# A change to a kernel

A Trainium2 kernel in Tile. Each change is traced through the code before it is run; then its result is given, and at the end why.

## The inputs

From the reference program:

~~~python
D_MODEL = 1024
BATCH = 1
SEQ = 512
DEPTH = 2
DEC_BATCH = 1
DEC_SEQ = 256
PAST_LEN = 128
A_GROUPS = ((128, 1), (512, 4), (2048, 16))
A_HEADS = 8
A_HEAD_DIM = 64
A_WIDTH = A_HEADS * A_HEAD_DIM
A_QKV_W = len(A_GROUPS) * A_WIDTH
B_HEADS = 4
B_DK = 128
B_DV = 256
B_KW = B_HEADS * B_DK
B_VW = B_HEADS * B_DV
B_GATE_RANK = 16
B_GATE_TAU = 16.0
B_CHUNK = 64
D_FF = 4 * D_MODEL
EPS = 1e-6
NEG = -1e30
IN_SPLITS = [A_QKV_W, A_QKV_W, A_QKV_W,
             B_KW, B_KW, B_VW, B_VW,
             B_GATE_RANK, B_GATE_RANK,
             D_MODEL, D_MODEL]
IN_COLS = int(sum(IN_SPLITS))
IN_SPLIT_POINTS = [int(c) for c in np.cumsum(IN_SPLITS)[:-1]]
kernel_name = "hybrid_dilated_gla_encoder"
_drawn_inputs = setup_inputs
def setup_inputs(seed: int = 0) -> dict:
    key = jax.random.key(seed)
    ks = jax.random.split(key, 16)
    f32 = jnp.float32
    def nrm(k, shape, scale):
        return jax.random.normal(k, shape, f32) * scale
    return {
        "x_prompt": nrm(ks[0], (BATCH, SEQ, D_MODEL), 1.0),
        "x_sample": nrm(ks[1], (DEC_BATCH, DEC_SEQ, D_MODEL), 1.0),
        "norm_mix_g": 1.0 + nrm(ks[2], (DEPTH, D_MODEL), 0.02),
        "w_in": nrm(ks[3], (DEPTH, D_MODEL, IN_COLS), D_MODEL ** -0.5),
        "gla_w_gate_fwd": nrm(ks[4], (DEPTH, B_GATE_RANK, B_KW), B_GATE_RANK ** -0.5),
        "gla_b_gate_fwd": nrm(ks[5], (DEPTH, B_KW), 0.1),
        "gla_w_gate_bwd": nrm(ks[6], (DEPTH, B_GATE_RANK, B_KW), B_GATE_RANK ** -0.5),
        "gla_b_gate_bwd": nrm(ks[7], (DEPTH, B_KW), 0.1),
        "gla_norm_g": 1.0 + nrm(ks[8], (DEPTH, B_DV), 0.02),
        "w_branch_a": nrm(ks[9], (DEPTH, A_WIDTH, D_MODEL), A_WIDTH ** -0.5),
        "w_branch_b": nrm(ks[10], (DEPTH, B_VW, D_MODEL), B_VW ** -0.5),
        "w_out": nrm(ks[11], (DEPTH, D_MODEL, D_MODEL), D_MODEL ** -0.5),
        "norm_ffn_g": 1.0 + nrm(ks[12], (DEPTH, D_MODEL), 0.02),
        "w_ff1": nrm(ks[13], (DEPTH, D_MODEL, D_FF), D_MODEL ** -0.5),
        "w_ff2": nrm(ks[14], (DEPTH, D_FF, D_MODEL), D_FF ** -0.5),
        "final_norm_g": 1.0 + nrm(ks[15], (D_MODEL,), 0.02),
    }
def setup_inputs(seed=0):
    import zlib
    import numpy as np
    out = dict(_drawn_inputs(seed))
    spreads = {}
    factors = {'norm_mix_g': 2.862,
     'gla_b_gate_fwd': 3.953,
     'gla_b_gate_bwd': 4.224,
     'gla_norm_g': 6.832,
     'final_norm_g': 8.11,
     'norm_ffn_g': 8.0}
    for name, (base, spread) in spreads.items():
        noise = np.random.default_rng([zlib.crc32(name.encode()), seed]).standard_normal(out[name].shape)
        drawn = base * np.exp(spread * noise) if base else spread * noise
        out[name] = __import__('jax').numpy.asarray(drawn.astype(out[name].dtype))
    for name, factor in factors.items():
        out[name] = (out[name] * factor).astype(out[name].dtype)
    return out
~~~

## The kernel

This version passes the check below. Parts that the changes do not touch are left out, as marked.

~~~python
from contextlib import ExitStack
import numpy as np
import concourse.bass as bass
import concourse.tile as tile
from concourse import mybir
from concourse._compat import with_exitstack
F32 = mybir.dt.float32
F32R = mybir.dt.float32r
U8 = mybir.dt.uint8
AF = mybir.ActivationFunctionType
ALU = mybir.AluOpType
DM = 1024
SEQ = 512
DEC = 256
T = SEQ + DEC
DEPTH = 2
EPS = 1e-6
BIG = 1e30
NT = T // 128
NK = DM // 128
C_VA = 3072
C_QB = 4608
C_KB = 5120
C_VB = 5632
C_RB = 6656
C_GL = 7680
# ... lines 27 to 52 stand in the diff
    mats[:, 0:128] = (le - (s <= 63)) / 16
    mats[:, 128:256] = le / 16
    mats[:, 256:384] = (ge - (s >= 64)) / 16
    mats[:, 384:512] = ge / 16
    mats[:, 512:640] = (s > c) / 16.0
    mats[:, 640:768] = (s < c) / 16.0
# ... lines 59 to 65 stand in the diff
    PS = bass.MemoryType.PSUM
# ... lines 67 to 75 stand in the diff
    def b3(name, dt=F32, shape=(128, T)):
# ... lines 77 to 82 stand in the diff
        return pmx.tile(list(shape), F32, tag="pm", name=name)
    def sub(out, x, hi):
        nc.vector.tensor_tensor(out, x, hi.bitcast(F32), op=ALU.subtract)
    mats = b3("mats0", shape=(128, 512))
    mats1 = b3("mats1")
    nc.sync.dma_start(out=mats, in_=a["mats"][:, 0:512])
    nc.sync.dma_start(out=mats1, in_=a["mats"][:, 512:1280])
    cumT = cst.tile([128, 2, 256], F32R, name="cumT")
    nc.vector.tensor_copy(cumT.rearrange("p a b -> p (a b)"), mats)
    cumD = cst.tile([128, 2, 128], F32R, name="cumD")
    nc.vector.tensor_copy(cumD.rearrange("p a b -> p (a b)"), mats1[:, 0:256])
    ident = cst.tile([128, 128], F32, name="ident")
    nc.vector.tensor_copy(ident, mats1[:, 256:384])
    ones = cst.tile([128, 128], F32, name="ones")
    nc.vector.tensor_copy(ones, mats1[:, 384:512])
    mask = cst.tile([128, 256], U8, name="mask")
    nc.vector.tensor_copy(mask, mats1[:, 512:768])
    gmix = cst.tile([128, DEPTH, NK], F32, name="gmix")
    gffn = cst.tile([128, DEPTH, NK], F32, name="gffn")
# ... lines 102 to 115 stand in the diff
        c = 0
        for src, n in parts:
            nc.sync.dma_start(out=raw[:, :, c:c + n], in_=src.rearrange("(k p) c -> p k c", p=128))
            c += n
        hi = wsp.tile([128, nk, nco], F32R, tag="w", name="whi")
        lo = wsp.tile([128, nk, nco], F32R, tag="w", name="wlo")
        nc.scalar.copy(hi, raw)
        sub(lo, raw, hi)
# ... lines 124 to 164 stand in the diff
        def __init__(self):
            self.acc = {t0: b3("nacc", shape=(128, n)) for t0, n in SPLITS}
        def add(self, k, xt, t0, n):
            if k == 0:
                nc.scalar.activation(self.acc[t0], xt[:, t0:t0 + n], AF.Square)
                return
            sq = b3("sq", shape=(128, n))
            nc.scalar.activation(sq, xt[:, t0:t0 + n], AF.Square)
            nc.vector.tensor_tensor(self.acc[t0], self.acc[t0], sq, op=ALU.add)
        def rstd(self, t0, n):
            ss = pm("ss")
            nc.tensor.matmul(ss[:, :n], ones, self.acc[t0], start=True, stop=True)
            v = b3("nv", shape=(128, n))
            nc.vector.tensor_scalar(v, ss[:, :n], 1.0 / DM, EPS, op0=ALU.mult, op1=ALU.add)
            r = b3("nr", shape=(128, n))
            inv_sqrt(v, r, b3("nt", shape=(128, n)))
            return r
    def inv_sqrt(v, r, t):
        nc.scalar.activation(t, v, AF.Ln)
        nc.scalar.activation(r, t, AF.Exp, scale=-0.5)
        nc.vector.tensor_tensor(t, r, r, op=ALU.mult)
# ... lines 186 to 224 stand in the diff
                    if g == 0:
# ... lines 226 to 246 stand in the diff
        v1, v2 = b3("v1", shape=(128, NT, 128)), b3("v2", shape=(128, NT, 128))
        vd = v_dram
        for vt, t0, n in ((vsA, 0, SEQ), (vsB, SEQ, DEC)):
            nb = n // 128
            nc.sync.dma_start(out=vt[0:64, 0, :], in_=vd[t0:t0 + 64, c:c + 128])
            nc.sync.dma_start(out=vt[:, 1:nb, :],
                              in_=vd[t0 + 64:t0 + n - 64, c:c + 128].rearrange("(b p) c -> p b c", p=128))
            nc.sync.dma_start(out=vt[0:64, nb, :], in_=vd[t0 + n - 64:t0 + n, c:c + 128])
        for g, vt in ((1, v1), (2, v2)):
            cg = g * 512 + c
            nc.sync.dma_start(out=vt[:, 0:4, :], in_=vd[0:SEQ, cg:cg + 128].rearrange("(i r) c -> i r c", r=4))
            src = vd[SEQ:T, cg:cg + 128].rearrange("(i t r) c -> r i t c", t=2, r=2)
            for rr in range(2):
# ... lines 260 to 269 stand in the diff
                hi = 192 if b in (3, 5) else 256
            c0, kx = (lo, 128), (128 - lo, hi - 128)
            pt = pm("pt", (128, 2, 2, 128))
            for hh in range(2):
                pb = slice(hh * 64, hh * 64 + 64)
                if kind == 0:
                    k0 = b * 128 - 64
                    nc.tensor.matmul(sp[:, hh, lo:hi], q[0][pb, b * 128:(b + 1) * 128], k[0][pb, k0 + lo:k0 + hi],
                                     start=True, stop=True)
                else:
# ... lines 280 to 294 stand in the diff
            ptm, ptx = s1("ptm", shape=(128, 2, 128)), s1("ptx", shape=(128, 2, 128))
            nc.scalar.copy(ptm[0:kx[0]], pt[0:kx[0], 0])
            nc.vector.tensor_copy(ptx[0:kx[1]], pt[0:kx[1], 1])
            op = pm("op", (128, 2, 64))
            for hh in range(2):
                hc = slice(hh * 64, hh * 64 + 64)
                if kind == 0:
                    vs, bl = (vsA, b) if b < 4 else (vsB, b - 4)
                    vm, vx = vs[0:kx[0], bl, hc], vs[0:kx[1], bl + 1, hc]
                else:
# ... lines 305 to 321 stand in the diff
            unit(0, b)
        on = b3("on", shape=(128, NT, 128))
        sn = st("sn", (128, NT, 4))
        odn = o_dram[:, p].rearrange("(b p) c -> p b c", p=128)
        nc.sync.dma_start(out=on, in_=odn[:, :, 0:128])
        nc.sync.dma_start(out=sn, in_=odn[:, :, 128:132])
        m = st("cm", (128, NT, 2))
        nc.vector.tensor_tensor(m, s0[:, 0], sn[:, :, 0:2], op=ALU.min)
        e = st("ce", (128, 2, NT, 2))
        nc.vector.tensor_tensor(e[:, 0], m, s0[:, 0], op=ALU.subtract)
        nc.vector.tensor_tensor(e[:, 1], m, sn[:, :, 0:2], op=ALU.subtract)
# ... lines 333 to 338 left out
        for i, t in ((0, o0), (1, on)):
            nc.vector.tensor_tensor(e[:, i], e[:, i], m, op=ALU.mult)
            tv = t.rearrange("p b (h c) -> p (b h) c", h=2)
            ev = e[:, i].rearrange("p b (h o) -> p (b h) o", o=1)
            nc.vector.tensor_tensor(tv, tv, ev.to_broadcast([128, 2 * NT, 64]), op=ALU.mult)
        nc.vector.tensor_tensor(o0, o0, on, op=ALU.add)
        mt = b3("mt")
        for t0, n in SPLITS:
            tp = pm("tp")
            for j in range(n // 128):
                nc.tensor.transpose(tp[:, j * 128:(j + 1) * 128], o0[:, t0 // 128 + j, :], ident)
            nc.vector.tensor_copy(mt[:, t0:t0 + n], tp[:, :n])
# ... lines 351 to 398 stand in the diff
            for j in range(n // 128):
# ... lines 400 to 429 stand in the diff
                nc.scalar.activation(eq, cp[:, :, 0:128], AF.Exp)
                nc.scalar.activation(ek, cp[:, :, 0:128], AF.Exp, scale=-1.0)
# ... lines 432 to 439 stand in the diff
                qh, ql = s1("qh", F32R, (128, 2, 128)), s1("ql", F32R, (128, 2, 128))
                nc.scalar.copy(qh, eb)
                sub(ql, eb, qh)
# ... lines 443 to 448 stand in the diff
            ah, al = s1("ah", F32R, (128, 2, 128)), s1("al", F32R, (128, 2, 128))
            nc.scalar.copy(ah, am)
            sub(al, am, ah)
            for j in range(2):
                att[b + j] = ah[:, j, :], al[:, j, :]
        def vv(b):
# ... lines 455 to 478 stand in the diff
            op = pm("go", (128, 256))
            mm = list(passes(*att[b], *vv(b)))
            for d in range(2):
                if (d, b) in state:
                    mm += passes(*qi[d, b], *state[d, b])
            for i, (x, y) in enumerate(mm):
                nc.tensor.matmul(op, x, y, start=(i == 0), stop=(i == len(mm) - 1))
            o = s1("o")
            nc.vector.tensor_copy(o, op)
# ... lines 488 to 493 stand in the diff
        mt = [b3("mbt") for _ in range(2)]
        for b in range(0, NT, 2):
            tp = pm("tp", (128, 2, 2, 128))
            for j in range(2):
                i, jj = divmod(b + j, 3)
                o = os[b + j]
                nc.vector.scalar_tensor_tensor(o, o, r[:, b + j:b + j + 1], gt[i][:, jj, :], op0=ALU.mult, op1=ALU.mult)
                for f in range(2):
                    nc.tensor.transpose(tp[:, f, j, :], o[:, f * 128:(f + 1) * 128], ident)
            for f in range(2):
                dst = mt[f][:, b * 128:(b + 2) * 128]
# ... lines 505 to 508 left out
    xT = [b3("xT") for _ in range(NK)]
    norm = Norm()
    xin = [(a["x_prompt"].rearrange("o s d -> (o s) d"), 0, SEQ), (a["x_sample"].rearrange("o s d -> (o s) d"), SEQ, DEC)]
    for src, t0, n in xin:
        rows = []
        for j in range(n // 128):
            for half in range(2):
                t = b3("xin", shape=(128, 512))
                nc.sync.dma_start(out=t, in_=src[j * 128:(j + 1) * 128, half * 512:(half + 1) * 512])
                rows.append(t)
        for k in range(NK):
            tp = pm("tp")
            for j in range(n // 128):
# ... lines 522 to 592 stand in the diff
            nc.sync.dma_start(out=t, in_=x_dram[k * 128:(k + 1) * 128, :])
            xT.append(t)
        norm = Norm()
        def evac(k, t0, n, acc, xT=xT, norm=norm):
# ... lines 597 to 632 stand in the diff
        nc.sync.dma_start(out=gfin[i], in_=a["final_norm_g"].rearrange("(o d) -> o d", o=1)[:, i * 512:(i + 1) * 512].to_broadcast([128, 512]))
    fs = st("fs", (128, NT, 2))
    for b in range(NT):
        xs = []
        for i in range(2):
            tp = pm("tp")
            for k in range(4):
                nc.tensor.transpose(tp[:, k * 128:(k + 1) * 128], xT[4 * i + k][:, b * 128:(b + 1) * 128], ident)
            xt = b3("xt", shape=(128, 512))
            nc.vector.tensor_copy(xt, tp)
# ... lines 643 to 649 left out
        dst = (y_prompt.rearrange("o s d -> (o s) d"), b) if b < 4 else (y_sample.rearrange("o s d -> (o s) d"), b - 4)
# ... lines 651 to 656 left out
def kernel(**inputs):
# ... lines 658 to 666 left out
    y_prompt = nc.dram_tensor("y_prompt", (1, SEQ, DM), F32, kind="ExternalOutput").ap()
    y_sample = nc.dram_tensor("y_sample", (1, DEC, DM), F32, kind="ExternalOutput").ap()
# ... lines 669 to 672 left out
~~~

## The check

Each version is built for the chip and then run in the instruction-level simulator with its race detector on. The run must end, and the outputs must be finite and agree with the reference within bounds. A version can fail by a data race, a semaphore race, a deadlock, NaN or inf, wrong values, a read of memory that it has not written, or a refusal by the build. The simulator fills memory that was never written with NaN and refuses most reads of bytes that still belong to an earlier tile. Tile gives a tile its slot at its first write; tiles of one tag take their slots in the order in which the code first writes them, while other ready work may be reordered; a deadlock over slots is found when the kernel is built.

## Change 1, to the kernel above

~~~diff
--- before.py
+++ after.py
@@ -27,26 +27,28 @@
 C_GA = 7712
 C_GB = 8736
 SPLITS = ((0, SEQ), (SEQ, DEC))
-VW = 1536 + 32
-VSL = VW // 4
+V_SLICES = tuple((i * 264, min(264, 1568 - i * 264)) for i in range(6))
+SLOPES = np.exp2(np.float32(-8.0) * np.arange(1, 25, dtype=np.float32) / np.float32(24)).astype(np.float32)
 def shape_constants():
     p = np.arange(128)
     f32 = np.float32
-    slopes = np.exp2(f32(-8.0) * np.arange(1, 25, dtype=f32) / f32(24)).astype(f32)
-    def bias(dist, ok, slope):
-        return np.where(ok, slope * dist.astype(f32), f32(BIG)).astype(f32)
-    out = np.empty((4, 128, 2, 3, 256), f32)
+    def bias(dist, ok):
+        return np.where(ok, dist, BIG).astype(f32)
     d0 = np.abs(np.arange(256)[None, :] - 64 - p[:, None])
     dp = np.abs(p[None, :] - p[:, None])
     same = (p[None, :] % 4) == (p[:, None] % 4)
     half = (p[None, :] // 64) == (p[:, None] // 64)
+    ratio = 2.0 ** (-8 / 3)
+    out = np.empty((128, 3, 256), f32)
+    out[:, 0] = bias(d0, d0 <= 64)
+    out[:, 1, :128] = bias(4 * dp, dp <= 64)
+    out[:, 1, 128:] = bias(4 * dp * ratio, same)
+    out[:, 2, :128] = bias(4 * dp, half)
+    out[:, 2, 128:] = bias(4 * dp * ratio, half & same)
+    qs = np.empty((128, 4, 2), f32)
     for h in range(8):
-        o = out[h // 2, :, h % 2]
-        o[:, 0] = bias(d0, d0 <= 64, slopes[h])
-        o[:, 1, :128] = bias(4 * dp, dp <= 64, slopes[8 + h])
-        o[:, 1, 128:] = bias(4 * dp, same, slopes[16 + h])
-        o[:, 2, :128] = bias(4 * dp, half, slopes[8 + h])
-        o[:, 2, 128:] = bias(4 * dp, half & same, slopes[16 + h])
+        for g in range(2):
+            qs[h % 2 * 64:h % 2 * 64 + 64, h // 2, g] = -0.125 / SLOPES[g * 8 + h]
     s, c = p[:, None], p[None, :]
     le, ge = (s <= c).astype(f32), (s >= c).astype(f32)
     mats = np.zeros((128, 1280), f32)
@@ -59,7 +61,7 @@
     mats[:, 768:896] = np.eye(128)
     mats[:, 896:1024] = 1.0
     mats[:, 1024:1152] = mats[:, 1152:1280] = s > c
-    return {"alibi": out, "mats": mats}
+    return {"alibi": out, "qscale": qs, "mats": mats}
 @with_exitstack
 def encoder(ctx: ExitStack, tc: tile.TileContext, a, y_prompt, y_sample):
     nc = tc.nc
@@ -67,9 +69,10 @@
     cst = ctx.enter_context(tc.tile_pool(name="cst", bufs=1))
     big = ctx.enter_context(tc.tile_pool(name="big", bufs=37))
     wraw = ctx.enter_context(tc.tile_pool(name="wraw", bufs=2))
-    wsp = ctx.enter_context(tc.tile_pool(name="wsp", bufs=8))
-    stp = ctx.enter_context(tc.tile_pool(name="stp", bufs=4))
+    wsp = ctx.enter_context(tc.tile_pool(name="wsp", bufs=6))
+    stp = ctx.enter_context(tc.tile_pool(name="stp", bufs=2))
     pac = ctx.enter_context(tc.tile_pool(name="pac", bufs=3, space=PS))
+    oht = ctx.enter_context(tc.tile_pool(name="oht", bufs=4))
     pmx = ctx.enter_context(tc.tile_pool(name="pmx", bufs=5, space=PS))
     drm = ctx.enter_context(tc.tile_pool(name="drm", bufs=1, space=bass.MemoryType.DRAM))
     scope = {}
@@ -77,6 +80,8 @@
         return big.tile(list(shape), dt, tag="b3", name=name)
     def s1(name, dt=F32, shape=(128, 256)):
         return scope["s1"].tile(list(shape), dt, tag="s1", name=name)
+    def k2(name, dt):
+        return scope["k2"].tile([128, 2, 256], dt, tag="k2", name=name)
     def st(name, shape):
         return stp.tile(list(shape), F32, tag=name, name=name)
     def pm(name, shape=(128, 512)):
@@ -102,14 +107,17 @@
     for l in range(DEPTH):
         nc.sync.dma_start(out=gmix[:, l, :], in_=a["norm_mix_g"][l].rearrange("(k p) -> p k", p=128))
         nc.sync.dma_start(out=gffn[:, l, :], in_=a["norm_ffn_g"][l].rearrange("(k p) -> p k", p=128))
-    glT = cst.tile([33, T], F32, name="glT")
-    nc.vector.memset(glT[32:33, :], 1.0)
-    wgate = cst.tile([33, 4, 256], F32, name="wgate")
-    nc.vector.memset(wgate, 0.0)
+    qsc = cst.tile([128, 4, 2], F32, name="qsc")
+    nc.sync.dma_start(out=qsc, in_=a["qscale"])
+    dist = cst.tile([128, 3, 256], F32, name="dist")
+    nc.sync.dma_start(out=dist, in_=a["alibi"])
+    glT = cst.tile([98, T], F32R, name="glT")
+    wgate = cst.tile([98, 1024], F32R, name="wgate")
     v_dram = drm.tile([T, 1536], F32, name="v_dram")
     o_dram = drm.tile([T, 4, 132], F32, name="o_dram")
     x_dram = drm.tile([DM, T], F32, name="x_dram")
     ma_dram = drm.tile([512, T], F32, name="ma_dram")
+    la_dram = drm.tile([T, 1024], F32, name="la_dram")
     mb_dram = drm.tile([DM, T], F32, name="mb_dram")
     def wunit(parts, nk, nco):
         raw = wraw.tile([128, nk, nco], F32, tag="raw", name="raw")
@@ -124,41 +132,47 @@
         return hi, lo
     def passes(hi, lo, xh, xl):
         return ((hi, xh), (hi, xl), (lo, xh))
-    def feat_units(w, c0, nkt):
-        return [wunit([(w[k * 128:(k + 4) * 128, c0:c0 + 256], 256)], 4, 256) for k in range(0, nkt, 4)]
-    def feat_mm(units, ci, x, t0, n):
+    def feat_mm(unit, ci, x, t0, n):
+        hi, lo = unit
         acc = pac.tile([128, 512], F32, tag="acc", name="acc")
-        nkt = 4 * len(units)
+        nkt = len(x)
         for k in range(nkt):
-            hi, lo = units[k // 4]
             xh, xl = x[k]
             for j, (wt, xt) in enumerate(passes(hi, lo, xh, xl)):
                 nc.tensor.matmul(
-                    acc[:, :n], wt[:, k % 4, ci * 128:(ci + 1) * 128], xt[:, t0:t0 + n],
+                    acc[:, :n], wt[:, k, ci * 128:(ci + 1) * 128], xt[:, t0:t0 + n],
                     start=(k == 0 and j == 0), stop=(k == nkt - 1 and j == 2))
         return acc
-    def feat_dense(w, c0, x, evac, ncol=256):
-        units = feat_units(w, c0, len(x))
-        for ci in range(ncol // 128):
+    def feat_units(w, c0, ncol, nkt):
+        step = 1024 // nkt
+        return [(c0 + u * step, wunit([(w[:nkt * 128, c0 + u * step:c0 + (u + 1) * step], step)], nkt, step))
+                for u in range(ncol // step)]
+    def feat_dense(w, c0, x, evac, ncol=128, stagger=0, between=None):
+        nkt = len(x)
+        per = 8 // nkt
+        tiles = ncol // 128
+        head = tiles - stagger
+        for i in range(0, head, per):
+            (_, u), = feat_units(w, c0 + i * 128, per * 128, nkt)
+            for ci in range(per):
+                for t0, n in SPLITS:
+                    evac(i + ci, t0, n, feat_mm(u, ci, x, t0, n))
+        if stagger:
+            units = [u for _, u in feat_units(w, c0 + head * 128, stagger * 128, nkt)]
             for t0, n in SPLITS:
-                evac(ci, t0, n, feat_mm(units, ci, x, t0, n))
-    def feat_dense_staggered(w, x, evac):
-        for g in range(3):
-            feat_dense(w, g * 256, x, lambda ci, t0, n, acc, g=g: evac(2 * g + ci, t0, n, acc))
-        units = feat_units(w, 768, len(x))
-        for t0, n in SPLITS:
-            for ci in range(2):
-                evac(6 + ci, t0, n, feat_mm(units, ci, x, t0, n))
+                for i, u in enumerate(units):
+                    evac(head + i, t0, n, feat_mm(u, 0, x, t0, n))
+                between(t0, n)
     def tok_dense(parts_of, nco, x, evac):
-        units = [wunit(parts_of(u), 2, nco) for u in range(4)]
+        units = [wunit(parts_of(u), 4, nco) for u in range(2)]
         for b in range(NT):
             acc = pac.tile([128, 512], F32, tag="acc", name="acc")
             for k in range(NK):
-                hi, lo = units[k // 2]
+                hi, lo = units[k // 4]
                 xh, xl = x[k]
                 for j, (wt, xt) in enumerate(passes(hi, lo, xh, xl)):
                     nc.tensor.matmul(
-                        acc[:, :nco], xt[:, b * 128:(b + 1) * 128], wt[:, k % 2, :],
+                        acc[:, :nco], xt[:, b * 128:(b + 1) * 128], wt[:, k % 4, :],
                         start=(k == 0 and j == 0), stop=(k == NK - 1 and j == 2))
             evac(b, acc)
     class Norm:
@@ -186,39 +200,38 @@
         nc.vector.tensor_tensor(t, t, v, op=ALU.mult)
         nc.vector.tensor_scalar(t, t, -0.5, 1.5, op0=ALU.mult, op1=ALU.add)
         nc.vector.tensor_tensor(r, r, t, op=ALU.mult)
-    def normed(xT, norm, g):
-        h = [(b3("hh", F32R), b3("hl", F32R)) for _ in range(NK)]
-        for t0, n in SPLITS:
+    class Normed:
+        def __init__(self):
+            self.h = [(b3("hh", F32R), b3("hl", F32R)) for _ in range(NK)]
+        def part(self, xT, norm, g, t0, n):
             r = norm.rstd(t0, n)
             for k in range(NK):
                 t = b3("ht", shape=(128, n))
                 nc.vector.scalar_tensor_tensor(t, xT[k][:, t0:t0 + n], g[:, k:k + 1], r, op0=ALU.mult, op1=ALU.mult)
-                nc.scalar.copy(h[k][0][:, t0:t0 + n], t)
-                sub(h[k][1][:, t0:t0 + n], t, h[k][0][:, t0:t0 + n])
-        return h
-    def split_from(dram, k):
+                hh, hl = (x[:, t0:t0 + n] for x in self.h[k])
+                nc.scalar.copy(hh, t)
+                sub(hl, t, hh)
+    def split_from(dram, k, alloc_hi, alloc_lo):
         x = b3("spl")
         nc.sync.dma_start(out=x, in_=dram[k * 128:(k + 1) * 128, :])
-        hi, lo = b3("sph", F32R), b3("spl2", F32R)
+        hi, lo = alloc_hi("sph", F32R), alloc_lo("spl2", F32R)
         nc.scalar.copy(hi, x)
         sub(lo, x, hi)
         return hi, lo
-    def by_class(ap, lo, n):
-        return ap.rearrange("p (i r) -> p r i", r=4)
     def put_classes(put, dst, acc, t0, n):
         if t0 == 0:
             put(dst[:, :SEQ].rearrange("p (r i) -> p r i", r=4), acc[:, :n].rearrange("p (i r) -> p r i", r=4))
         else:
             put(dst[:, SEQ:].rearrange("p (r i) -> p r i", r=4), acc[:, :n].rearrange("p (i r) -> p r i", r=4))
-    def attention_pair(p, w_in, h, later):
+    def attention_pair(p, w_in, h):
         q, k = [], []
         for g in range(3):
             for which, lst in ((0, q), (1, k)):
                 dst = b3("qk")
                 lst.append(dst)
-                def put(o, i, which=which):
+                def put(o, i, which=which, g=g):
                     if which == 0:
-                        nc.vector.tensor_scalar(o, i, -0.125, None, op0=ALU.mult)
+                        nc.vector.tensor_scalar(o, i, qsc[:, p, min(g, 1):min(g, 1) + 1], None, op0=ALU.mult)
                     else:
                         nc.scalar.copy(o, i)
                 def evac(ci, t0, n, acc, g=g, dst=dst, put=put):
@@ -226,21 +239,7 @@
                         put(dst[:, t0:t0 + n], acc[:, :n])
                     else:
                         put_classes(put, dst, acc, t0, n)
-                c0 = which * 1536 + g * 512 + p * 128
-                units = [wunit([(w_in[:, c0:c0 + 128], 128)], 8, 128)]
-                for t0, n in SPLITS:
-                    acc = pac.tile([128, 512], F32, tag="acc", name="acc")
-                    hi, lo = units[0]
-                    for kk in range(NK):
-                        xh, xl = h[kk]
-                        for j, (wt, xt) in enumerate(passes(hi, lo, xh, xl)):
-                            nc.tensor.matmul(
-                                acc[:, :n], wt[:, kk, :], xt[:, t0:t0 + n],
-                                start=(kk == 0 and j == 0), stop=(kk == NK - 1 and j == 2))
-                    evac(0, t0, n, acc)
-        bias = [b3("bias", shape=(128, 3, 256)) for _ in range(2)]
-        for hh in range(2):
-            nc.sync.dma_start(out=bias[hh], in_=a["alibi"][p, :, hh])
+                feat_dense(w_in, which * 1536 + g * 512 + p * 128, h, evac)
         c = p * 128
         vsA = b3("vsA", shape=(128, 5, 128))
         vsB = b3("vsB", shape=(128, 3, 128))
@@ -260,10 +259,9 @@
                 nc.sync.dma_start(out=vt[rr * 64:(rr + 1) * 64, 4:6, :], in_=src[rr])
         o0 = b3("o0", shape=(128, NT, 128))
         s0 = st("s0", (128, 2, NT, 2))
-        o12 = b3("o12", shape=(128, NT, 128))
-        s12 = st("s12", (128, NT, 4))
         def unit(kind, b):
             sp = pm("sp", (128, 2, 256))
+            oh = oht.tile([128, 132], F32, tag="oh", name="oh") if kind else None
             lo, hi = 0, 256
             if kind == 0:
                 lo = 64 if b in (0, 4) else 0
@@ -280,15 +278,16 @@
                     for g in (1, 2):
                         nc.tensor.matmul(sp[:, hh, (g - 1) * 128:g * 128], q[g][pb, b * 128:(b + 1) * 128],
                                          k[g][pb, b * 128:(b + 1) * 128], start=True, stop=True)
-                bt = bias[hh][:, 0 if kind == 0 else (1 if b < 4 else 2), :]
+                bt = dist[:, 0 if kind == 0 else (1 if b < 4 else 2), :]
+                slope = float(SLOPES[(0 if kind == 0 else 8) + 2 * p + hh])
                 if kind == 0:
                     nm, ls = s0[:, 0, b, hh:hh + 1], s0[:, 1, b, hh:hh + 1]
                 else:
-                    nm, ls = s12[:, b, hh:hh + 1], s12[:, b, 2 + hh:3 + hh]
+                    nm, ls = oh[:, 128 + hh:129 + hh], oh[:, 130 + hh:131 + hh]
                 t = s1("t")
                 nc.vector.tensor_tensor_reduce(out=t[:, lo:hi], in0=sp[:, hh, lo:hi], in1=bt[:, lo:hi], op0=ALU.add,
-                                               op1=ALU.min, scale=1.0, scalar=3e38, accum_out=nm)
-                pr = s1("pr")
+                                               op1=ALU.min, scale=slope, scalar=3e38, accum_out=nm)
+                pr = t
                 nc.scalar.activation(pr[:, lo:hi], t[:, lo:hi], AF.Exp, bias=nm, scale=-1.0, accum_out=ls)
                 for g in range(2):
                     nc.tensor.transpose(pt[0:kx[g], g, hh, :], pr[:, c0[g]:c0[g] + kx[g]], ident)
@@ -305,17 +304,14 @@
                     vm, vx = v1[:, b, hc], v2[:, b, hc]
                 nc.tensor.matmul(op[:, hh, :], ptm[0:kx[0], hh, :], vm, start=True, stop=False)
                 nc.tensor.matmul(op[:, hh, :], ptx[0:kx[1], hh, :], vx, start=False, stop=True)
-            dst = o0 if kind == 0 else o12
-            nc.vector.tensor_copy(dst[:, b, :], op.rearrange("p a b -> p (a b)"))
+            nc.vector.tensor_copy(oh[:, 0:128] if kind else o0[:, b, :], op.rearrange("p a b -> p (a b)"))
             if kind == 1:
                 if b < 4:
-                    rows = [(slice(0, 128), o_dram[0:SEQ, p].rearrange("(i r) c -> r i c", r=4)[b])]
+                    nc.sync.dma_start(out=o_dram[0:SEQ, p].rearrange("(i r) c -> r i c", r=4)[b], in_=oh)
                 else:
                     od = o_dram[SEQ:T, p].rearrange("(i r) c -> r i c", r=4)
-                    rows = [(slice(rr * 64, rr * 64 + 64), od[2 * (b - 4) + rr]) for rr in range(2)]
-                for ps, od in rows:
-                    nc.sync.dma_start(out=od[:, 0:128], in_=o12[ps, b, :])
-                    nc.sync.dma_start(out=od[:, 128:132], in_=s12[ps, b, :])
+                    for rr in range(2):
+                        nc.sync.dma_start(out=od[2 * (b - 4) + rr], in_=oh[rr * 64:rr * 64 + 64, :])
         for b in range(NT):
             unit(1, b)
         for b in range(NT):
@@ -351,48 +347,28 @@
         nc.sync.dma_start(out=ma_dram[p * 128:(p + 1) * 128, :], in_=mt)
     def gla_head(hd, w_in, h, gn):
         qt, kt = b3("gq"), b3("gk")
-        units = [wunit([(w_in[k * 128:(k + 4) * 128, C_QB + hd * 128:C_QB + (hd + 1) * 128], 128),
-                        (w_in[k * 128:(k + 4) * 128, C_KB + hd * 128:C_KB + (hd + 1) * 128], 128)], 4, 256)
-                 for k in (0, 4)]
-        for ci in range(2):
-            for t0, n in SPLITS:
-                acc = feat_mm(units, ci, h, t0, n)
-                if ci == 0:
-                    nc.vector.tensor_scalar(qt[:, t0:t0 + n], acc[:, :n], 128.0 ** -0.5, None, op0=ALU.mult)
+        for c0, dst in ((C_QB, qt), (C_KB, kt)):
+            def evac(ci, t0, n, acc, c0=c0, dst=dst):
+                if c0 == C_QB:
+                    nc.vector.tensor_scalar(dst[:, t0:t0 + n], acc[:, :n], 128.0 ** -0.5, None, op0=ALU.mult)
                 else:
-                    nc.scalar.copy(kt[:, t0:t0 + n], acc[:, :n])
+                    nc.scalar.copy(dst[:, t0:t0 + n], acc[:, :n])
+            feat_dense(w_in, c0 + hd * 128, h, evac)
         vh = [b3("vh", F32R, (128, 3, 256)) for _ in range(2)]
         vl = [b3("vl", F32R, (128, 3, 256)) for _ in range(2)]
         gt = [b3("gt", F32, (128, 3, 256)) for _ in range(2)]
-        def evac(b, acc):
+        def evac_v(b, acc):
             i, j = divmod(b, 3)
             nc.scalar.copy(vh[i][:, j, :], acc[:, 0:256])
             sub(vl[i][:, j, :], acc[:, 0:256], vh[i][:, j, :])
+        def evac_r(b, acc):
+            i, j = divmod(b, 3)
             th = s1("th")
-            nc.scalar.activation(th, acc[:, 256:512], AF.Tanh, scale=0.5)
-            nc.vector.scalar_tensor_tensor(th, th, 1.0, acc[:, 256:512], op0=ALU.add, op1=ALU.mult)
+            nc.scalar.activation(th, acc[:, 0:256], AF.Tanh, scale=0.5)
+            nc.vector.scalar_tensor_tensor(th, th, 1.0, acc[:, 0:256], op0=ALU.add, op1=ALU.mult)
             nc.vector.tensor_tensor(gt[i][:, j, :], th, gn, op=ALU.mult)
-        tok_dense(lambda u: [(w_in[u * 256:(u + 1) * 256, C_VB + hd * 256:C_VB + (hd + 1) * 256], 256),
-                             (w_in[u * 256:(u + 1) * 256, C_RB + hd * 256:C_RB + (hd + 1) * 256], 256)], 512, h, evac)
-        lah = [b3("lah", F32R, (128, 3, 256)) for _ in range(2)]
-        lal = [b3("lal", F32R, (128, 3, 256)) for _ in range(2)]
-        for b in range(0, NT, 2):
-            z = pm("z", (128, 2, 256))
-            for j in range(2):
-                nc.tensor.matmul(z[:, j, :], glT[:, (b + j) * 128:(b + j + 1) * 128], wgate[:, hd, :],
-                                 start=True, stop=True)
-            for j in range(2):
-                i, jj = divmod(b + j, 3)
-                e = s1("le")
-                nc.scalar.activation(e, z[:, j, :], AF.Abs)
-                nc.scalar.activation(e, e, AF.Exp, scale=-1.0)
-                nc.scalar.activation(e, e, AF.Ln, bias=1.0)
-                nc.vector.scalar_tensor_tensor(e, z[:, j, :], 0.0, e, op0=ALU.min, op1=ALU.subtract)
-                nc.scalar.copy(lah[i][:, jj, :], e)
-                sub(lal[i][:, jj, :], e, lah[i][:, jj, :])
-        def la(b, d):
-            i, j = divmod(b, 3)
-            return lah[i][:, j, d * 128:(d + 1) * 128], lal[i][:, j, d * 128:(d + 1) * 128]
+        for c0, evac in ((C_VB, evac_v), (C_RB, evac_r)):
+            tok_dense(lambda u: [(w_in[u * 512:(u + 1) * 512, c0 + hd * 256:c0 + (hd + 1) * 256], 256)], 256, h, evac)
         ktok = b3("ktok", shape=(128, NT, 128))
         for t0, n in SPLITS:
             tp = pm("tp")
@@ -400,30 +376,23 @@
                 nc.tensor.transpose(tp[:, j * 128:(j + 1) * 128], kt[:, t0 + j * 128:t0 + (j + 1) * 128], ident)
             nc.scalar.copy(ktok[:, t0 // 128:(t0 + n) // 128, :], tp[:, :n].rearrange("p (b c) -> p b c", c=128))
         need_kd = ((0, 1, 2, 4), (1, 2, 3, 5))
-        kdh, kdl = {}, {}
-        for d in range(2):
-            dp = pm("dp", (128, 4, 128))
-            for i, b in enumerate(need_kd[d]):
-                for j, x in enumerate(la(b, d)):
-                    nc.tensor.matmul(dp[:, i, :], cumD[:, d, :], x, start=(j == 0), stop=(j == 1))
-            kd = b3("kd", shape=(128, 4, 128))
-            nc.scalar.activation(kd, dp, AF.Exp)
-            h4, l4 = b3("kdh", F32R, (128, 4, 128)), b3("kdl", F32R, (128, 4, 128))
-            b0 = need_kd[d][0]
-            nc.vector.tensor_tensor(kd[:, 0:3], kd[:, 0:3], ktok[:, b0:b0 + 3], op=ALU.mult)
-            nc.vector.tensor_tensor(kd[:, 3], kd[:, 3], ktok[:, need_kd[d][3]], op=ALU.mult)
-            nc.scalar.copy(h4, kd)
-            sub(l4, kd, h4)
-            for i, b in enumerate(need_kd[d]):
-                kdh[d, b], kdl[d, b] = h4[:, i, :], l4[:, i, :]
-        qi, att, dec = {}, {}, st("dec", (128, 2, NT))
+        kdh, kdl, qi, att, dec = {}, {}, {}, {}, st("dec", (128, 2, NT))
         for b in range(0, NT, 2):
+            lraw = k2("lraw", F32)
+            nc.sync.dma_start(out=lraw, in_=la_dram[b * 128:(b + 2) * 128, hd * 256:(hd + 1) * 256]
+                              .rearrange("(j p) c -> p j c", p=128))
+            lh, ll = k2("lh", F32R), k2("ll", F32R)
+            nc.scalar.copy(lh, lraw)
+            sub(ll, lraw, lh)
+            qv = qt[:, b * 128:(b + 2) * 128].rearrange("p (j c) -> p j c", j=2)
+            kv = kt[:, b * 128:(b + 2) * 128].rearrange("p (j c) -> p j c", j=2)
             ap = [pm("ap", (128, 2, 128)) for _ in range(2)]
             for d in range(2):
+                dc = slice(d * 128, (d + 1) * 128)
                 cp = pm("cp", (128, 2, 256))
                 for j in range(2):
-                    for i, x in enumerate(la(b + j, d)):
-                        nc.tensor.matmul(cp[:, j, :], x, cumT[:, d, :], start=(i == 0), stop=(i == 1))
+                    for i, x in enumerate((lh, ll)):
+                        nc.tensor.matmul(cp[:, j, :], x[:, j, dc], cumT[:, d, :], start=(i == 0), stop=(i == 1))
                 eq = s1("eq", shape=(128, 2, 128))
                 eb = s1("eb", shape=(128, 2, 128))
                 ek = s1("ek", shape=(128, 2, 128))
@@ -432,8 +401,6 @@
                 nc.scalar.activation(eb, cp[:, :, 128:256], AF.Exp)
                 last = 127 if d == 0 else 0
                 nc.vector.tensor_copy(dec[:, d, b:b + 2], eb[:, :, last])
-                qv = qt[:, b * 128:(b + 2) * 128].rearrange("p (j c) -> p j c", j=2)
-                kv = kt[:, b * 128:(b + 2) * 128].rearrange("p (j c) -> p j c", j=2)
                 nc.vector.tensor_tensor(eq, eq, qv, op=ALU.mult)
                 nc.vector.tensor_tensor(ek, ek, kv, op=ALU.mult)
                 nc.vector.tensor_tensor(eb, eb, qv, op=ALU.mult)
@@ -443,6 +410,19 @@
                 for j in range(2):
                     qi[d, b + j] = qh[:, j, :], ql[:, j, :]
                     nc.tensor.matmul(ap[d][:, j, :], ek[:, j, :], eq[:, j, :], start=True, stop=True)
+                js = [j for j in range(2) if b + j in need_kd[d]]
+                sj = slice(js[0], js[-1] + 1)
+                dp = pm("dp", (128, 2, 128))
+                for i, x in enumerate((lh, ll)):
+                    nc.tensor.matmul(dp[:, sj, :], cumD[:, d, :], x[:, sj, dc], start=(i == 0), stop=(i == 1))
+                kd = s1("kd", shape=(128, 2, 128))
+                nc.scalar.activation(kd[:, sj], dp[:, sj], AF.Exp)
+                nc.vector.tensor_tensor(kd[:, sj], kd[:, sj], ktok[:, b + sj.start:b + sj.stop, :], op=ALU.mult)
+                kh, kl = s1("kdh", F32R, (128, 2, 128)), s1("kdl", F32R, (128, 2, 128))
+                nc.scalar.copy(kh[:, sj], kd[:, sj])
+                sub(kl[:, sj], kd[:, sj], kh[:, sj])
+                for j in js:
+                    kdh[d, b + j], kdl[d, b + j] = kh[:, j, :], kl[:, j, :]
             am = s1("am", shape=(128, 2, 128))
             nc.scalar.copy(am, ap[0])
             nc.vector.copy_predicated(am, mask.rearrange("p (j c) -> p j c", j=2), ap[1])
@@ -455,24 +435,25 @@
             i, j = divmod(b, 3)
             return vh[i][:, j, :], vl[i][:, j, :]
         state = {}
-        for d, chains in ((0, ((0, 1, 2, 3), (4, 5))), (1, ((3, 2, 1, 0), (5, 4)))):
-            for chain in chains:
-                prev = None
-                for b, nxt in zip(chain[:-1], chain[1:]):
-                    up = pm("up", (128, 256))
-                    v_h, v_l = vv(b)
-                    for i, (x, y) in enumerate(passes(kdh[d, b], kdl[d, b], v_h, v_l)):
-                        nc.tensor.matmul(up, x, y, start=(i == 0), stop=(i == 2))
-                    sn = s1("sn")
-                    if prev is None:
-                        nc.vector.tensor_copy(sn, up)
-                    else:
-                        nc.vector.scalar_tensor_tensor(sn, prev, dec[:, d, b:b + 1], up, op0=ALU.mult, op1=ALU.add)
-                    prev = sn
-                    sh, sl = s1("sh", F32R), s1("sl", F32R)
-                    nc.scalar.copy(sh, sn)
-                    sub(sl, sn, sh)
-                    state[d, nxt] = sh, sl
+        def carry(d, b, nxt, prev):
+            up = pm("up", (128, 256))
+            v_h, v_l = vv(b)
+            for i, (x, y) in enumerate(passes(kdh[d, b], kdl[d, b], v_h, v_l)):
+                nc.tensor.matmul(up, x, y, start=(i == 0), stop=(i == 2))
+            sn = s1("sn")
+            if prev is None:
+                nc.vector.tensor_copy(sn, up)
+            else:
+                nc.vector.scalar_tensor_tensor(sn, prev, dec[:, d, b:b + 1], up, op0=ALU.mult, op1=ALU.add)
+            sh, sl = s1("sh", F32R), s1("sl", F32R)
+            nc.scalar.copy(sh, sn)
+            sub(sl, sn, sh)
+            state[d, nxt] = sh, sl
+            return sn
+        for chain in ((3, 2, 1, 0), (5, 4)):
+            prev = None
+            for b, nxt in zip(chain[:-1], chain[1:]):
+                prev = carry(1, b, nxt, prev)
         ssum = st("ssum", (128, NT))
         os = []
         for b in range(NT):
@@ -488,6 +469,8 @@
             sq = s1("osq")
             nc.scalar.activation(sq, o, AF.Square, accum_out=ssum[:, b:b + 1])
             os.append(o)
+            if b not in (3, 5):
+                fwd = carry(0, b, b + 1, None if b in (0, 4) else fwd)
         r, t = st("grs", (128, NT)), st("grt", (128, NT))
         nc.vector.tensor_scalar(ssum, ssum, 1.0 / 256, EPS, op0=ALU.mult, op1=ALU.add)
         inv_sqrt(ssum, r, t)
@@ -522,71 +505,99 @@
                 nc.tensor.transpose(tp[:, j * 128:(j + 1) * 128], rows[2 * j + k // 4][:, (k % 4) * 128:(k % 4 + 1) * 128], ident)
             nc.vector.tensor_copy(xT[k][:, t0:t0 + n], tp[:, :n])
             norm.add(k, xT[k], t0, n)
-    gfin = None
+    nh = Normed()
+    for t0, n in SPLITS:
+        nh.part(xT, norm, gmix[:, 0, :], t0, n)
     for l in range(DEPTH):
         w_in = a["w_in"][l]
         mixers = ExitStack()
-        scope["s1"] = mixers.enter_context(tc.tile_pool(name=f"sml{l}", bufs=36))
+        scope["s1"] = mixers.enter_context(tc.tile_pool(name=f"sml{l}", bufs=38))
+        scope["k2"] = mixers.enter_context(tc.tile_pool(name=f"smk{l}", bufs=3))
         for k in range(NK):
             nc.sync.dma_start(out=x_dram[k * 128:(k + 1) * 128, :], in_=xT[k])
-        h = normed(xT, norm, gmix[:, l, :])
-        for sl in range(4):
-            def parts(u, sl=sl):
-                rows = slice(u * 256, (u + 1) * 256)
-                c0 = C_VA + sl * VSL
-                if sl < 3:
-                    return [(w_in[rows, c0:c0 + VSL], VSL)]
-                return [(w_in[rows, c0:C_QB], VSL - 32), (w_in[rows, C_GL:C_GL + 32], 32)]
-            def evac(b, acc, sl=sl):
-                t = b3("vst", shape=(128, VSL))
-                nc.scalar.copy(t, acc[:, :VSL]) if b % 2 else nc.vector.tensor_copy(t, acc[:, :VSL])
-                n = VSL if sl < 3 else VSL - 32
-                nc.sync.dma_start(out=v_dram[b * 128:(b + 1) * 128, sl * VSL:sl * VSL + n], in_=t[:, :n])
-                if sl == 3:
-                    tp = pm("tp")
-                    nc.tensor.transpose(tp[0:32, 0:128], t[:, n:], ident)
-                    nc.vector.tensor_copy(glT[0:32, b * 128:(b + 1) * 128], tp[0:32, 0:128])
-            tok_dense(parts, VSL, h, evac)
+        h = nh.h
+        raw = wraw.tile([98, 4, 256], F32, tag="raw", name="graw")
+        nc.vector.memset(raw, 0.0)
         for i, (w, bs) in enumerate((("gla_w_gate_fwd", "gla_b_gate_fwd"), ("gla_w_gate_bwd", "gla_b_gate_bwd"))):
             cs = slice(i * 128, (i + 1) * 128)
-            nc.sync.dma_start(out=wgate[i * 16:(i + 1) * 16, :, cs], in_=a[w][l].rearrange("r (h c) -> r h c", h=4))
-            nc.sync.dma_start(out=wgate[32:33, :, cs], in_=a[bs][l:l + 1].rearrange("o (h c) -> o h c", h=4))
+            for r0 in (0, 32, 64):
+                nc.sync.dma_start(out=raw[r0 + i * 16:r0 + (i + 1) * 16, :, cs], in_=a[w][l].rearrange("r (h c) -> r h c", h=4))
+            for r0 in (96, 97):
+                nc.sync.dma_start(out=raw[r0:r0 + 1, :, cs], in_=a[bs][l:l + 1].rearrange("o (h c) -> o h c", h=4))
+        rawf = raw.rearrange("p h c -> p (h c)")
+        nc.scalar.copy(wgate, rawf)
+        sub(wgate[64:97, :], rawf[64:97, :], wgate[64:97, :])
+        for c0, nco in V_SLICES:
+            nv = min(nco, 1536 - c0)
+            def parts(u, c0=c0, nco=nco, nv=nv):
+                rows = slice(u * 512, (u + 1) * 512)
+                out = [(w_in[rows, C_VA + c0:C_VA + c0 + nv], nv)]
+                return out + ([(w_in[rows, C_GL:C_GL + 32], 32)] if nv < nco else [])
+            def evac(b, acc, c0=c0, nco=nco, nv=nv):
+                t = s1("vst")if nco <= 256 else b3("vst", shape=(128, 264))
+                nc.scalar.copy(t[:, :nv], acc[:, :nv]) if b % 2 else nc.vector.tensor_copy(t[:, :nv], acc[:, :nv])
+                nc.sync.dma_start(out=v_dram[b * 128:(b + 1) * 128, c0:c0 + nv], in_=t[:, :nv])
+                if nv == nco:
+                    return
+                gx = s1("gx", F32R, (128, 128))
+                gl = acc[:, nv:nco]
+                nc.scalar.copy(gx[:, 0:32], gl)
+                sub(gx[:, 32:64], gl, gx[:, 0:32])
+                nc.vector.tensor_copy(gx[:, 64:96], gx[:, 0:32].bitcast(F32))
+                nc.vector.tensor_copy(gx[:, 96:98], ones[:, 0:2])
+                tp = pm("tp")
+                nc.tensor.transpose(tp[0:98, 0:128], gx[:, 0:98].bitcast(F32), ident)
+                nc.vector.tensor_copy(glT[:, b * 128:(b + 1) * 128], tp[0:98, 0:128])
+            tok_dense(parts, nco, h, evac)
+        for b in range(NT):
+            for i in range(2):
+                z = pm("z")
+                nc.tensor.matmul(z, glT[:, b * 128:(b + 1) * 128], wgate[:, i * 512:(i + 1) * 512], start=True, stop=True)
+                e = k2("le", F32).rearrange("p a c -> p (a c)")
+                nc.scalar.activation(e, z, AF.Abs)
+                nc.scalar.activation(e, e, AF.Exp, scale=-1.0)
+                nc.scalar.activation(e, e, AF.Ln, bias=1.0)
+                nc.vector.scalar_tensor_tensor(e, z, 0.0, e, op0=ALU.min, op1=ALU.subtract)
+                nc.sync.dma_start(out=la_dram[b * 128:(b + 1) * 128, i * 512:(i + 1) * 512], in_=e)
         gn = cst.tile([128, 256], F32, tag="gn", name="gn")
         nc.sync.dma_start(out=gn, in_=a["gla_norm_g"][l:l + 1, :].to_broadcast([128, 256]))
         nc.vector.tensor_scalar(gn, gn, 0.5, None, op0=ALU.mult)
         for p in range(4):
-            attention_pair(p, w_in, h, None)
+            attention_pair(p, w_in, h)
         for hd in range(4):
             gla_head(hd, w_in, h, gn)
-        xa = [split_from(ma_dram, k) for k in range(4)]
-        ta = [None] * NK
-        for g in range(4):
-            sg = [b3("sga") for _ in range(2)]
-            feat_dense(w_in, C_GA + g * 256, h, lambda ci, t0, n, acc, sg=sg: nc.scalar.activation(
-                sg[ci][:, t0:t0 + n], acc[:, :n], AF.Tanh, scale=0.5))
-            def evac(ci, t0, n, acc, g=g, sg=sg):
-                s = sg[ci][:, t0:t0 + n]
-                nc.vector.scalar_tensor_tensor(s, s, 1.0, acc[:, :n], op0=ALU.add, op1=ALU.mult)
-                ta[2 * g + ci] = sg[ci]
-            feat_dense(a["w_branch_a"][l], g * 256, xa, evac)
-        sgb = [b3("sgb") for _ in range(NK)]
-        for g in range(4):
-            feat_dense(w_in, C_GB + g * 256, h, lambda ci, t0, n, acc, g=g: nc.scalar.activation(
-                sgb[2 * g + ci][:, t0:t0 + n], acc[:, :n], AF.Tanh, scale=0.5))
-        xb = [split_from(mb_dram, k) for k in range(NK)]
-        mg = [None] * NK
-        for g in range(4):
-            def evac(ci, t0, n, acc, g=g):
-                k = 2 * g + ci
-                s = sgb[k][:, t0:t0 + n]
-                nc.vector.scalar_tensor_tensor(s, s, 1.0, acc[:, :n], op0=ALU.add, op1=ALU.mult)
-                nc.vector.tensor_tensor(s, s, ta[k][:, t0:t0 + n], op=ALU.add)
-                if mg[k] is None:
-                    mg[k] = b3("mgh", F32R), b3("mgl", F32R)
-                mh, ml = mg[k]
-                nc.scalar.copy(mh[:, t0:t0 + n], s)
-                sub(ml[:, t0:t0 + n], s, mh[:, t0:t0 + n])
-            feat_dense(a["w_branch_b"][l], g * 256, xb, evac)
+        mixers.close()
+        ffn = ExitStack()
+        ffp = ffn.enter_context(tc.tile_pool(name=f"ffp{l}", bufs=14))
+        def f3(name, dt):
+            return ffp.tile([128, T], dt, tag="f3", name=name)
+        xa = [split_from(ma_dram, k, f3, f3) for k in range(4)]
+        ta = []
+        for k in range(NK):
+            ta.append(b3("sga"))
+            feat_dense(w_in, C_GA + k * 128, h, lambda ci, t0, n, acc, s=ta[k]: nc.scalar.activation(
+                s[:, t0:t0 + n], acc[:, :n], AF.Tanh, scale=0.5))
+        def evac(k, t0, n, acc):
+            s = ta[k][:, t0:t0 + n]
+            nc.vector.scalar_tensor_tensor(s, s, 1.0, acc[:, :n], op0=ALU.add, op1=ALU.mult)
+        feat_dense(a["w_branch_a"][l], 0, xa, evac, ncol=DM)
+        xb = [split_from(mb_dram, k, f3, f3 if k < 6 else b3) for k in range(NK)]
+        sgb = []
+        for k in range(NK):
+            sgb.append(b3("sgb"))
+            feat_dense(w_in, C_GB + k * 128, h, lambda ci, t0, n, acc, s=sgb[k]: nc.scalar.activation(
+                s[:, t0:t0 + n], acc[:, :n], AF.Tanh, scale=0.5))
+        mg = []
+        def evac(k, t0, n, acc):
+            s = sgb[k][:, t0:t0 + n]
+            nc.vector.scalar_tensor_tensor(s, s, 1.0, acc[:, :n], op0=ALU.add, op1=ALU.mult)
+            nc.vector.tensor_tensor(s, s, ta[k][:, t0:t0 + n], op=ALU.add)
+            if len(mg) <= k:
+                mg.append((b3("mgh", F32R), b3("mgl", F32R)))
+            mh, ml = mg[k]
+            nc.scalar.copy(mh[:, t0:t0 + n], s)
+            sub(ml[:, t0:t0 + n], s, mh[:, t0:t0 + n])
+        feat_dense(a["w_branch_b"][l], 0, xb, evac, ncol=DM)
         xT = []
         for k in range(NK):
             t = b3("xT")
@@ -597,36 +608,35 @@
             x = xT[k][:, t0:t0 + n]
             nc.vector.scalar_tensor_tensor(x, acc[:, :n], 0.5, x, op0=ALU.mult, op1=ALU.add)
             norm.add(k, xT[k], t0, n)
-        feat_dense_staggered(a["w_out"][l], mg, evac)
-        mixers.close()
-        ffn = ExitStack()
-        ffp = ffn.enter_context(tc.tile_pool(name=f"ffp{l}", bufs=12))
-        h = normed(xT, norm, gffn[:, l, :])
+        fh = Normed()
+        feat_dense(a["w_out"][l], 0, mg, evac, ncol=DM, stagger=3,
+                   between=lambda t0, n: fh.part(xT, norm, gffn[:, l, :], t0, n))
+        h = fh.h
         last = l == DEPTH - 1
         norm = None if last else Norm()
         for c in range(4):
             hid = []
-            for g in range(4):
-                hid += [(b3("hih", F32R), ffp.tile([128, T], F32R, tag="hil", name="hil")) for _ in range(2)]
-                def evac(ci, t0, n, acc, g=g, hid=hid):
-                    hh, hl = hid[2 * g + ci]
+            for k in range(8):
+                hid.append((b3("hih", F32R), f3("hil", F32R)))
+                def evac(ci, t0, n, acc, hh=hid[k][0], hl=hid[k][1]):
                     r = b3("rl", shape=(128, n))
                     nc.scalar.activation(r, acc[:, :n], AF.Relu)
                     nc.vector.tensor_tensor(r, r, acc[:, :n], op=ALU.mult)
                     nc.scalar.copy(hh[:, t0:t0 + n], r)
                     sub(hl[:, t0:t0 + n], r, hh[:, t0:t0 + n])
-                feat_dense(a["w_ff1"][l], c * 1024 + g * 256, h, evac)
+                feat_dense(a["w_ff1"][l], c * 1024 + k * 128, h, evac)
             def evac2(k, t0, n, acc, xT=xT, c=c, norm=norm):
                 x = xT[k][:, t0:t0 + n]
                 nc.vector.tensor_tensor(x, x, acc[:, :n], op=ALU.add)
                 if c == 3 and norm is not None:
                     norm.add(k, xT[k], t0, n)
             w2 = a["w_ff2"][l][c * 1024:(c + 1) * 1024, :]
-            if c == 3:
-                feat_dense_staggered(w2, hid, evac2)
+            if c == 3 and not last:
+                nh = Normed()
+                feat_dense(w2, 0, hid, evac2, ncol=DM, stagger=3,
+                           between=lambda t0, n: nh.part(xT, norm, gmix[:, l + 1, :], t0, n))
             else:
-                for g in range(4):
-                    feat_dense(w2, g * 256, hid, lambda ci, t0, n, acc, g=g, e=evac2: e(2 * g + ci, t0, n, acc))
+                feat_dense(w2, 0, hid, evac2, ncol=DM)
         ffn.close()
     gfin = [b3("gfin", shape=(128, 512)) for _ in range(2)]
     for i in range(2):
~~~

### Trace

1. Hunks, in order.
- Constants: `V_SLICES` (6 slices of 264, last 248), `alibi` becomes unsloped distance [128,3,256], new `qscale`.
- Pools: `wsp` 8→6, `stp` 4→2, new `oht` 4, tag `k2`.
- `qsc`, `dist`, `glT` [98,T] F32R, `wgate` [98,1024] F32R, `la_dram`.
- `feat_mm`/`feat_units`/`feat_dense` rewritten; `tok_dense` uses 2 units of 4 k-tiles.
- `Normed` class; `split_from` takes allocators.
- Attention: q scaled by `qsc`, `scale=slope`, `pr = t`, `oh` replaces `o12`/`s12`.
- GLA: v and r split; `la` read from `la_dram`; `kd` in `s1`; forward carry moved into the output loop.
- Layer: `s1` 36→38, `k2` 3, gate setup, `gx`, `ffp` 14, stagger 3.

2. SBUF, bytes per partition. `big` 37×3072 = 113664 both times.
Before: `wraw` 2×4096 = 8192, `wsp` 8×4096 = 32768, `s1` 36×1024 = 36864, `glT`+`wgate` 7168. Sum 84992.
After: the largest unit is [128,4,264] = 4224. `wraw` 8448, `wsp` 25344, `oht` 4×528 = 2112 (2176 padded), `s1` 38912, `k2` 3×2048 = 6144, `dist` 3072, `qsc` 32, `glT`+`wgate` 7168. Sum 91296.
Constants: `cumT` 2048, `cumD` 1024, `ident` 512, `ones` 512, `mask` 256, `gmix`/`gffn` 128, `gn` 1024 = 5504. `stp` at 2 bufs is about 1200 unpadded.
Total about 113664+91296+5504+1200 = 211664 against about 208 KiB. It fits with about 1 KiB left. FFN phase: `ffp` 43008 replaces 45056 of `s1`+`k2`, so it is smaller.

3. Attention arithmetic. Old: t = −0.125·qk + slope·dist. New: in0 = qk·(−0.125/slope), plus dist, times `scale=slope`. This matches if scale multiplies the op0 result; the Trainium skill does not say. Group 2 reuses `min(g,1)` = slope[8+h]. Its bias is 4dp·2^(−8/3), and slope[16+h]/slope[8+h] = 2^(−8·8/24), so they agree. `qs[h%2*64:…, h//2, g]` matches partitions `pb` of pair p. BIG×slope stays finite. `pr = t` is an in-place Exp over identical columns.

4. `oh`: columns 128:130 come from the DVE accumulator, 130:132 from ACT, 0:128 from the copy of `op`. All 132 columns are written before the DMA. For b=4, rr=1: `od[1]` ← partitions 64:128, as in the old rows. Four slots are released by DMAs that depend on nothing later.

5. `V_SLICES`: last c0 = 1320, nco = 248, nv = 216, so nv+32 = 248. `s1("vst")` is [128,256] and holds 216 columns. Rows `u*512` give k = 4. `gl = acc[:,216:248]`.

6. Gate matmul. `raw` [98,4,256] is zeroed, then rows 0:32, 32:64 and 64:96 get the weights and rows 96 and 97 the bias. `wgate` = hi everywhere, then rows 64:97 become lo (start partition 64, both inputs alike). `gx` columns are hi, lo, hi, 1, 1. The product is hi·Whi + lo·Whi + hi·Wlo + blo + bhi, which is right. Only columns 0:98 of `gx` are transposed, and all are written. Columns run (h, direction·128), matching `hd*256` and `dc` at the `la_dram` read. `z` is 512 fp32, one bank.

7. `k2` with 3 slots: `lraw`, `lh`, `ll` live together, exactly 3. The next `lraw` takes the slot freed after `sub`. The next `lh` waits for this trip's `cp`/`dp` matmuls, which need nothing from the next trip through `k2`.

8. `s1` in `gla_head`, 38 slots. Does the count of held tiles exceed it?
Per trip of the b loop the held tiles are `qh`,`ql` ×2 directions (4), `kh`,`kl` ×2 (4) and `ah`,`al` (2): 10 tiles, 30 over three trips.
`js`: b=0 gives d0 {0,1}, d1 {1}; b=2 gives d0 {0}, d1 {0,1}; b=4 gives d0 {0}, d1 {1}. None is empty.
Peak in trip 3, d=1: 20 + 4 held, then `eq`,`eb`,`ek`,`qh`,`ql`,`kd`,`kh`,`kl` make 32; `eq`/`ek` free after the `ap` matmul. This fits.
Backward chain from 30:
- carry(3→2): `sn`,`sh`,`sl` give 33.
- carry(2→1): the `up` matmuls free the d1 b=2 `kh`/`kl` pair (31); `sn` 32, old `sn` freed 31, `sh`,`sl` 33.
- carry(1→0): pair freed 31, then 33; the last `sn` frees, 32.
- carry(5→4): pair freed 30, +3 = 33, then 32.
Output b=0: state[1,0] frees (30), `o`, `sq` give 32, then 31, and the carry adds 3 for 34. At b=1 the `qi`, `att` and state tiles free. Peak is about 35, under 38. `fwd` is assigned at b=0 and b=4 before any use.

9. `pmx`, 5 slots: `ap[0]`, `cp`, `dp`, then `ap[1]`, `cp`, `dp`. Only the two `ap` tiles stay; `cp` and `dp` free after their Exps. `dp[:, sj]` is one accumulation group with `start` on i=0, at most 256 columns.

10. `wsp`, 6 slots: stagger 3 holds 3 units = 6 tiles, exactly. `between` allocates none. With `w_branch_a`, nkt=4, step=256, per=2, and `feat_units` returns one unit as unpacked. With ncol=128 and nkt=8: one unit.

11. `ffp`, 14 slots. `xa` takes 8. `xb` takes 8 hi + 6 lo = 14. The first 6 are free; the rest need `xa`, whose last readers are the `w_branch_a` matmuls, earlier in code. Those need `wraw`, `wsp`, `pac` and `ta`, and no new `ffp` slot. `hil` needs 8 per chunk and `xb` is dead by then. During chunk c+1, old 8 plus new 6, and the old ones free without them.

12. `big`, 37 slots.
- Branch stage: `h` 16 + `ta` 8 + `xb` lo 2 + `sgb` 8 = 34, plus transient `spl`. `h` frees before `mg`.
- Layer start: `xT` 8 frees after the `x_dram` DMAs.
- `w_out`: `mg` 16 + `xT` 8 + `nacc` 2 = 26. `between(0,512)`: `nv`,`nr`,`nt` make 29, and `nacc[0]`, `nv`, `nt` free, leaving 26 (with `nr`).

13. `fh.part` at t0=0 writes `hh`,`hl` for all 8 k, first writes of 16 [128,T] tiles, plus `ht`. Held: `mg` 16, `xT` 8, `nacc[512]` 1, `nr` 1 = 26. Eleven slots are free. k=0..4 take 10 (36), `ht` for k=5 takes the 37th, and `hh5` needs a 38th; `ht` frees only after `hl5` is written. Can `mg` free? Its last readers are the t0=512 staggered matmuls, which need no `big` slot, but each needs a `pac` slot. `pac` has 3. The three t0=0 accs were evacuated before `between`, so all three t0=512 groups can run on TensorE, which has only the `rstd` matmul ahead of them. Then all 16 `mg` tiles release with no evacuation needed. Three `pac` slots against three staggered units close this exactly. The same holds for `w_ff2`: `hih` 8 + `xT` 8 + `h` dead, with more room.

14. No certain fault was found. The tight places are the SBUF total (step 2, about 1 KiB spare), the `big` slots in `between` (step 13) and the meaning of `scale=slope`. The riskiest new access is the `hh5` write in `fh.part`, closed by `pac` `bufs=3` matching `stagger=3`. The remaining risks are a build refusal, then a slot deadlock. The forecast is a pass.

Verdict before the run: it passes the check (chance of passing: 66 in 100).

### Result

The version passed the check.

## Why change 1 passed

A near version deadlocked:

~~~text
DeadlockException: Deadlock detected!
Tile spl2_8972 (needed by I-8974, InstTensorTensor from kernel.py::90) is waiting for a slot of tag 'f3' of pool 'ffp0' (bufs=14); all of that tag's slots are held by sph_8935, sph_8941, sph_8947, sph_8953, sph_8959, sph_8965, sph_8971, spl2_8936, spl2_8942, spl2_8948, spl2_8954, spl2_8960, spl2_8966, spl_8969.
Tile whi_9653 (needed by I-9655, InstTensorCopy from kernel.py::130) is waiting for a slot of tag 'w' of pool 'wsp' (bufs=6); all of that tag's slots are held by whi_9455, whi_9521, whi_9587, wlo_9456, wlo_9522, wlo_9588.
[cut]
~~~

From that version to this one:

~~~diff
--- before.py
+++ after.py
@@ -212,8 +212,8 @@
                 nc.scalar.copy(hh, t)
                 sub(hl, t, hh)
-    def split_from(dram, k, alloc):
-        x = alloc("spl", F32)
+    def split_from(dram, k, alloc_hi, alloc_lo):
+        x = b3("spl")
         nc.sync.dma_start(out=x, in_=dram[k * 128:(k + 1) * 128, :])
-        hi, lo = alloc("sph", F32R), alloc("spl2", F32R)
+        hi, lo = alloc_hi("sph", F32R), alloc_lo("spl2", F32R)
         nc.scalar.copy(hi, x)
         sub(lo, x, hi)
@@ -572,5 +572,5 @@
         def f3(name, dt):
             return ffp.tile([128, T], dt, tag="f3", name=name)
-        xa = [split_from(ma_dram, k, b3) for k in range(4)]
+        xa = [split_from(ma_dram, k, f3, f3) for k in range(4)]
         ta = []
         for k in range(NK):
@@ -582,5 +582,5 @@
             nc.vector.scalar_tensor_tensor(s, s, 1.0, acc[:, :n], op0=ALU.add, op1=ALU.mult)
         feat_dense(a["w_branch_a"][l], 0, xa, evac, ncol=DM)
-        xb = [split_from(mb_dram, k, f3) for k in range(NK)]
+        xb = [split_from(mb_dram, k, f3, f3 if k < 6 else b3) for k in range(NK)]
         sgb = []
         for k in range(NK):
~~~

The deciding place is tag `f3` (`bufs=14`), which has no spare slot. `feat_mm` reads every `x[k]` for each output tile, so all 16 `xb` tiles (8 hi, 8 lo) stay live until the last `w_branch_b` group. The rule comes from the code and the message: tiles that must be live together cannot outnumber their tag's slots.

The near version put `spl`, `sph` and `spl2` all in `f3`. The message lists 7 `sph`, 6 `spl2` and `spl_8969`, which makes 14. The seventh lo tile, `spl2_8972`, waits for a slot. `spl_8969` frees only after that `sub`, and the other 13 wait for matmuls that need all of `xb`. The `wsp` line is likely a consequence: three weight units whose matmuls wait on `xb`. Tile found this while building, so there was no program.

Two lines keep the passing version right. `f3 if k < 6 else b3` leaves 8 + 6 = 14 tiles in `f3`, and `x = b3("spl")` keeps the staging tile out of it. Each is needed (not run). Without the first, 16 tiles want 14 slots. Without the second, k=7 holds 7 + 6 + `spl` = 14 and its `sph` has no slot. `big` then holds 16 + 8 + 2 + 8 = 34 of 37, plus `spl`.

On a chip. No chip run of this version is shown, and a pass in the simulator leaves that open.

The trace in hindsight. The forecast was right. The counts hold, but steps 13 and 14 overstate one point: `pac` `bufs=3` is not an exact fit, because the `scalar_tensor_tensor` in the `w_out` `evac` frees an `acc` without taking a `big` slot. Step 11 decided it: "`xb` takes 8 hi + 6 lo = 14", with step 12 counting the two lo tiles and `spl` in `big`. Step 14 left `ffp` out of its tight places, although that tag has no spare slot and the near version deadlocked on it.

Step 2's "about 1200" for `stp` is an estimate, since left-out lines could add tags; the printed tags give 1008 unpadded. Step 3 rested on a guess about `scale=slope`.

The pass settles the SBUF fit, the `hh5` slot of step 13 and, in the simulator only, the meaning of `scale`. That `pac` `bufs=3` is what closes step 13 is not run.

To carry over. When a change moves the operand tiles of an accumulating matmul loop to another pool tag, count every tile of that tag the loop needs live together, plus the staging tile of the last one written if it is in that tag too, against that tag's `bufs`.
